# A change to a kernel

A Trainium2 kernel in raw Bass. Each change is traced through the code before it is run; then its result is given, and at the end why.

## The inputs

From the reference program:

~~~python
D_MODEL = 1024
BATCH = 1
SEQ = 256
DEPTH = 2
DEC_BATCH = 1
DEC_SEQ = 256
PAST_LEN = 128
GRID_W = 64
N_MIXERS = 2
N_RWKV = (DEPTH + 1) // 2
N_ATTN = DEPTH // 2
RW_HEAD = 64
RW_HEADS = D_MODEL // RW_HEAD
LORA_W = 64
LORA_A = 64
LORA_V = 32
LORA_G = 128
GN_EPS = 64e-5
AT_HEAD = 128
AT_QH = D_MODEL // AT_HEAD
AT_KVH = 2
AT_GROUP = AT_QH // AT_KVH
Q_BLOCK = 128
ROPE_THETA = 10000.0
D_FF = 2816
NORM_EPS = 1e-6
F32 = jnp.float32
kernel_name = 'hybrid_rwkv7_axial_gqa_encoder'
_drawn_inputs = setup_inputs
def setup_inputs(seed: int = 0) -> dict:
    key = jax.random.key(seed)
    ks = iter(jax.random.split(key, 48))
    D, F, H, N = D_MODEL, D_FF, RW_HEADS, RW_HEAD
    NR, NA = N_RWKV, N_ATTN
    def nrm(shape, scale):
        return jax.random.normal(next(ks), shape, F32) * scale
    def uni(shape, lo, hi):
        return jax.random.uniform(next(ks), shape, F32, lo, hi)
    qkv_w = (AT_QH + 2 * AT_KVH) * AT_HEAD
    return {
        'x_prompt': nrm((BATCH, SEQ, D), 1.0),
        'x_sample': nrm((DEC_BATCH, DEC_SEQ, D), 1.0),
        'c_prompt': nrm((BATCH, D), 1.0),
        'c_sample': nrm((DEC_BATCH, D), 1.0),
        'ada_w': nrm((DEPTH, D, 6 * D), 0.5 * D ** -0.5),
        'ada_b': nrm((DEPTH, 6 * D), 0.02),
        'norm_g': 1.0 + nrm((DEPTH, 4, D), 0.02),
        'rw_mu': uni((NR, 6, D), 0.0, 1.0),
        'rw_rkv': nrm((NR, 3, D, D), D ** -0.5),
        'rw_w0': uni((NR, 2, D), -6.0, -1.0),
        'rw_wA': nrm((NR, 2, D, LORA_W), D ** -0.5),
        'rw_wB': nrm((NR, 2, LORA_W, D), 0.1 * LORA_W ** -0.5),
        'rw_a0': nrm((NR, 2, D), 0.1),
        'rw_aA': nrm((NR, 2, D, LORA_A), D ** -0.5),
        'rw_aB': nrm((NR, 2, LORA_A, D), 0.1 * LORA_A ** -0.5),
        'rw_gA': nrm((NR, D, LORA_G), D ** -0.5),
        'rw_gB': nrm((NR, LORA_G, D), LORA_G ** -0.5),
        'rw_kk': 0.85 + nrm((NR, D), 0.02),
        'rw_ka': 1.0 + nrm((NR, D), 0.02),
        'rw_rk': nrm((NR, H, N), 0.1),
        'rw_lnx': jnp.stack([1.0 + nrm((NR, D), 0.02), nrm((NR, D), 0.02)], axis=1),
        'rw_o': nrm((NR, D, D), D ** -0.5),
        'rw_v0': nrm((NR - 1, D), 0.1),
        'rw_vA': nrm((NR - 1, D, LORA_V), D ** -0.5),
        'rw_vB': nrm((NR - 1, LORA_V, D), LORA_V ** -0.5),
        'at_qkv': nrm((NA, D, qkv_w), D ** -0.5),
        'at_qk_g': 1.0 + nrm((NA, 2, AT_HEAD), 0.02),
        'at_o': nrm((NA, D, D), D ** -0.5),
        'ffn_up': nrm((DEPTH, D, 2 * F), D ** -0.5),
        'ffn_conv_w': nrm((DEPTH, 3, F), 3 ** -0.5),
        'ffn_conv_b': nrm((DEPTH, F), 0.02),
        'ffn_down': nrm((DEPTH, F, D), F ** -0.5),
    }
def setup_inputs(seed=0):
    import zlib
    import numpy as np
    out = dict(_drawn_inputs(seed))
    spreads = {}
    factors = {'norm_g': 2.855,
     'rw_wA': 38.657,
     'rw_wB': 37.186,
     'rw_a0': 4.645,
     'rw_aA': 4.864,
     'rw_aB': 4.948,
     'rw_kk': 38.84,
     'rw_ka': 4.883,
     'at_qk_g': 8.0,
     'ffn_conv_b': 7.969}
    for name, (base, spread) in spreads.items():
        noise = np.random.default_rng([zlib.crc32(name.encode()), seed]).standard_normal(out[name].shape)
        drawn = base * np.exp(spread * noise) if base else spread * noise
        out[name] = __import__('jax').numpy.asarray(drawn.astype(out[name].dtype))
    for name, factor in factors.items():
        out[name] = (out[name] * factor).astype(out[name].dtype)
    return out
~~~

## The kernel

This version passes the check below. Parts that the changes do not touch are left out, as marked.

~~~python
from contextlib import ExitStack
import numpy as np
import concourse.bass as bass
from concourse import mybir
F32 = mybir.dt.float32
F32R = mybir.dt.float32r
ALU = mybir.AluOpType
ACT = mybir.ActivationFunctionType
AX_X = mybir.AxisListType.X
P = 128
D = 1024
KT = D // P
NSEQ = 2
SEQ = 256
TOK = NSEQ * SEQ
DEPTH = 2
# ... lines 17 to 19 left out
NDIR = 2
C = 64
NCH = TOK // C
# ... lines 23 to 30 left out
C_ADAB = 0
C_NORM = C_ADAB + DEPTH * 48
C_MU = C_NORM + DEPTH * 4 * KT
C_PAIR = C_MU + 6 * KT
NPP = 9
C_QKG = C_PAIR + KT * NPP
C_FFN = C_QKG + 2
NPARAM = C_FFN + DEPTH * FT * 4
K_ONES = 0
K_BLK = K_ONES + P
K_ID = K_BLK + P
K_GM = K_ID + P
K_NT = K_GM + NDIR * P
K_M1 = K_NT + NDIR * C
K_LV = K_M1 + NDIR * C
K_RES = K_LV + NDIR * LEVELS * C
K_COS = K_RES + TOK
K_SIN = K_COS + SEQ
K_EPS = K_SIN + SEQ
K_SEL = K_EPS + 2
K_EYE = K_SEL + NSEQ
NCONST = K_EYE + C
CG = 32
NCG = P // CG
def constants():
# ... lines 56 to 61 left out
    for n in range(NDIR):
        before = (i[:, None] < i[None, :]) if n == 0 else (i[:, None] > i[None, :])
# ... lines 64 to 68 left out
        t[:, K_M1 + n * C:K_M1 + (n + 1) * C] = np.tile((before.T & same(2)) | np.eye(C, dtype=bool), (2, 1))
# ... lines 70 to 79 left out
    t[:, K_COS:K_COS + SEQ] = np.tile(np.cos(ang).T, (2, 1))
# ... lines 81 to 87 left out
def encoder_trunk(nc, xT, cT, params, consts, ada_w, proj_w, lora_a, pair_w, gate_w, sel_w, rw_o, at_kv, at_q, at_o,
                  ffn_up, ffn_down, yT):
    ctx = ExitStack()
    ADA = 4
    ADA_PAIRS = KT - 2
    LATE_FIRST = ADA + ADA_PAIRS
    LATE_ROUNDS = (DEPTH * 6 * D // TOK - LATE_FIRST) // 2
    MC = TOK // P
    with ctx:
        sb = lambda name, shape: ctx.enter_context(nc.sbuf_tensor(name, shape, F32))
        sem = lambda name: ctx.enter_context(nc.semaphore(name))
        x_res = sb("x_res", [P, KT, TOK])
        pt = sb("pt", [P, NPARAM])
        ct = sb("ct", [P, NCONST])
        mod = sb("mod", [P, DEPTH * 6 * KT, NSEQ])
        gs = sb("gs", [P, KT, NSEQ])
        csil = sb("csil", [P, KT, CG])
        derived = sb("derived", [P, KT, 2])
        pcur = sb("pcur", [P, NPP + 2])
        fcur = sb("fcur", [P, 2, 4])
# ... lines 108 to 114 stand in the diff
        def view(*tensors):
            with ExitStack() as here:
                return [here.enter_context(nc.sbuf_tensor(name, shape, kind)) for name, shape, kind in tensors]
        h_pad, o_res, area = view(
            ("h_pad", [P, KT, NSEQ, SEQ + 2], F32),
            ("o_res", [P, KT, TOK], F32),
            ("area", [P, AREA], F32))
        h_lo_pad, h_hi, ff_hi, ff_lo, ffs, split_w, raw_w = view(
            ("h_lo_pad", [P, KT, NSEQ, SEQ + 2], F32R),
# ... lines 124 to 147 left out
        ps = ctx.enter_context(nc.psum_tensor("ps", [P, 8, 512], F32))
        k_all, r_all, v_all = (big[:, n * KT * TOK:(n + 1) * KT * TOK].rearrange("p (k t) -> p k t", k=KT) for n in range(3))
        projections = ((k_all, 2), (r_all, 0), (v_all, 3))
        mix_out = k_all
# ... lines 152 to 165 left out
        nt, mt, mc, xc = (part(1024).rearrange("p (n c s) -> p n c s", n=NDIR, c=NCH) for _ in range(4))
# ... lines 167 to 179 left out
        x0s = ring[:, 1, 6 * TOK:6 * TOK + 256].rearrange("p (n q i) -> p n q i", n=NDIR, q=NSEQ)
# ... lines 181 to 183 left out
        sq2 = (gm_flat[:, 0:TOK], gm_flat[:, TOK:2 * TOK])
        NTMP = 4
# ... lines 186 to 191 stand in the diff
        key_sq = tuple(area[:, BIG + 12 * 1024 + n * TOK:BIG + 12 * 1024 + (n + 1) * TOK] for n in range(4))
        x_mix = tuple(ring[:, 0, n * TOK:(n + 1) * TOK] for n in range(2))
        mix4 = tuple(ring[:, 0, n * TOK:(n + 1) * TOK] for n in range(2, 6))
        lora_w = ring[:, 1, 0:3 * D]
        arf = arn_odd
        h_lo = h_lo_pad[:, :, :, 1:SEQ + 1]
        att_hi = ff_hi[:, 0:KT, :]
        FU = NSEQ * (SEQ + 2)
        u_pad = tuple(ffs[:, n * FU:(n + 1) * FU].rearrange("p (q t) -> p q t", q=NSEQ) for n in range(2))
        conv = tuple(ffs[:, 2 * FU + n * TOK:2 * FU + (n + 1) * TOK] for n in range(2))
        out_sq = conv
        out_sum = sx[:, 0, :, :, :].rearrange("p n q i -> p (n q i)")
# ... lines 204 to 222 left out
        ones = ct[:, K_ONES:K_ONES + P]
        blk = ct[:, K_BLK:K_BLK + P]
        ident = ct[:, K_ID:K_ID + P]
        seqs = lambda ap: ap.rearrange("p (q t) -> p q t", q=NSEQ)
# ... lines 227 to 232 left out
        late_rows = tuple(sx[:, n, :, :, :].rearrange("p n q i -> p (n q i)") for n in range(2))
        chunks = lambda ap: ap.rearrange("p (c t) -> p c t", c=NCH)
# ... lines 235 to 241 stand in the diff
        all_done = sem("all_done")
# ... lines 243 to 249 stand in the diff
        proj_even, proj_odd = sem("proj_even"), sem("proj_odd")
        ada_row, ada_cols, ada_taken = sem("ada_row"), sem("ada_cols"), sem("ada_taken")
        late_in, late_done, late_row, late_cols, late_taken = (pair_of(n) for n in (
            "late_in", "late_done", "late_row", "late_cols", "late_taken"))
        sq_ready, sq_used = sem("sq_ready"), sem("sq_used")
# ... lines 255 to 260 stand in the diff
        piece_in = [sem(f"piece_in{r}") for r in range(NRAW)]
        w_hi, w_lo, w_used = sem("w_hi"), sem("w_lo"), sem("w_used")
        copied = sem("copied")
# ... lines 264 to 272 left out
        head_sum = sem("head_sum")
        kdf, kd_sum, bon_in = sem("kdf"), sem("kd_sum"), sem("bon_in")
# ... lines 275 to 281 stand in the diff
        x0_mm, x0_ev, u_mm, u_ev = (sem(n) for n in ("x0_mm", "x0_ev", "u_mm", "u_ev"))
        s_mm, s_ev, states_out = sem("s_mm"), sem("s_ev"), sem("states_out")
        y_mm, y_in = sem("y_mm"), sem("y_in")
        mean_mm, centred, dev_sq, var_mm, var_root = (sem(n) for n in (
# ... lines 286 to 292 stand in the diff
        a_tr, a_te, a_pv, a_o = sem("a_tr"), sem("a_te"), sem("a_pv"), sem("a_o")
# ... lines 294 to 302 left out
            def wait(self, n=None):
                if self.n:
                    self.eng.wait_ge(self.own, self.n if n is None else n)
# ... lines 306 to 330 left out
        def _(sp):
# ... lines 332 to 361 left out
            def mlp(l):
                def up(i, late=False):
                    for r in range(NRAW):
                        load(pieces_.n + NRAW * i + r, r, ffn_up[l, i, r], D)
                        if late and r >= 2:
                            sp.wait_ge(late_done[r - 2], i)
                            late_load(i, r - 2)
                if l == 0:
                    up(0)
                    sp.wait_ge(moving, 2 * KT)
# ... lines 372 to 381 left out
            sp.wait_ge(lora_mm, 1)
            def modulation_half(n):
                src = blocks(ada_w[ADA + n // 2])[:, :, n % 2 * 2 * P:(n % 2 + 1) * 2 * P]
                sp.dma_start(pair_blk, src).then_inc(pair_ada_in, 16)
            modulation_half(0)
            sp.dma_start(gbt[:], gate_w[0]).then_inc(gate_in, 16)
            for i in range(-2, KT):
                if i + 3 < KT:
                    sp.wait_ge(projected, 4 * (i + 3))
                    sp.dma_start(pair_cols, pair_w[i + 3]).then_inc(pair_in, 16)
                if i >= 1:
                    sp.wait_ge(gate_mm, i)
                    sp.dma_start(gbt[:], gate_w[i]).then_inc(gate_in, 16)
                for n in (2 * i, 2 * i + 1):
                    if 0 <= n < 2 * ADA_PAIRS - 1:
# ... lines 397 to 403 stand in the diff
                load(pieces_.n + m, m, at_kv[m], D)
            pieces_.add(2 * KVH)
            with sp.Fori(0, QH // 2) as i:
                for s in range(2):
                    load(pieces_.n + 2 * i + s, s, at_q[i, s], D, 2)
# ... lines 409 to 411 left out
            for k in range(0, KT, 2):
                sp.wait_ge(scaled_used, 7 * KT + k + 2)
                sp.dma_start(yT[:, k:k + 2], x_res[:, k:k + 2]).then_inc(stored, 16)
            sp.wait_ge(stored, 16 * KT // 2)
        @block.tensor
# ... lines 417 to 428 stand in the diff
                wh, wl = split_w[:, s, 0], split_w[:, s, 1]
                total = tiles if total is None else total
                for k in range(tiles):
                    if fresh:
                        pe.wait_ge(moving, moved[0] + k + 1)
                    o, t = k * P, first + k
                    mm(bank, wh[:, o:o + P], hi[:, t], start=(t == 0), stop=False)
                    mm(bank, wh[:, o:o + P], lo[:, t], start=False, stop=False)
                    last = mm(bank, wl[:, o:o + P], hi[:, t], start=False, stop=(t == total - 1))
                last.then_inc(w_used, 1)
            moved = [0]
            sums = [0]
# ... lines 441 to 447 stand in the diff
                        pe.wait_ge(copied, w.copies + 4 * i + m + 1)
# ... lines 449 to 451 left out
            def modulation(bank, blk):
                for k in range(KT):
                    g = k % NCG * CG
                    last = mm(bank[g:g + CG, :], csil[:, k, :], blk[:, k, :], start=(k < NCG), stop=(k >= KT - NCG))
                return last
            def mlp(l):
# ... lines 458 to 476 left out
                with pe.Fori(0, KT // 2) as i:
                    for s in range(2):
                        pe.wait_ge(copied, w.copies + 2 * i + s + 3)
# ... lines 480 to 487 left out
            def selected(out, rows):
                for m in range(TOK // P):
                    last = mm(out[:, 2 * m:2 * m + 2], rows[:, m * P:(m + 1) * P], ct[:, K_SEL:K_SEL + NSEQ],
                              start=True, stop=True)
                return last
            def ada(n):
                pe.wait_ge(ada_in[n], 16)
                modulation(ps[:, 1 + n, :], ada_blk[n]).then_inc(ada_done, 1)
                if n == 0:
                    pe.wait_ge(ct_in, 16)
# ... lines 498 to 504 stand in the diff
                pe.wait_ge(proj_odd if m % 2 else proj_even, j * KT // 2 + m // 2 + 1)
# ... lines 506 to 582 left out
            def group_mean(b):
# ... lines 584 to 586 left out
                mm(ps[:, 6, :], blk, o_res[:, b, :], start=True, stop=True).then_inc(mean_mm, 1)
# ... lines 588 to 594 left out
            def system(q):
                if q:
                    pe.wait_ge(tr_in, 5 * q)
# ... lines 598 to 604 left out
            def first_factors(q):
                pe.wait_ge(ident_in, q + 1)
                for c in range(NCH):
# ... lines 608 to 614 stand in the diff
                        swapped = mm(ps[a:b, 5, o], ident[lo:hi, lo:hi], xc[lo:hi, 1, c, :], start=True, stop=True)
                        last = mm(ps[lo:hi, 3, o], xc[lo:hi, 1, c, :], ident[lo:hi, lo:hi], start=True, stop=True)
# ... lines 617 to 650 left out
            def grams(q):
                for g in range(6):
                    bank = (4, 5, 2, 3)[g % 4]
# ... lines 654 to 670 left out
            def transposed(q, groups):
                for g in groups:
                    bank = (2, 3, 4, 5, 1)[g]
# ... lines 674 to 677 left out
                    for c in range(NCH):
                        for lo, hi in halves:
                            src = (kbn[q % 2][lo:hi, g // 2, c, (g % 2) * C:(g % 2 + 1) * C] if g < 4
# ... lines 681 to 698 left out
            def solved(p, j):
# ... lines 700 to 705 left out
                if j < CPS - 1:
                    for n, q in lanes:
                        c = chunk(n, q, j)
                        for lo, hi in halves:
                            o = ps[lo:hi, 0, 256 + (2 * n + q) * C:256 + (2 * n + q + 1) * C]
                            mm(o, kb[lo:hi, n, 0, c, :], vt[lo:hi, c, :], start=(n == q == 0), stop=False, skip_group_check=True)
                            if j > 0:
                                mm(o, ident[lo:hi, lo:hi], states[lo:hi, j, n, q, :], start=False, stop=False,
                                   skip_group_check=True)
                    from_values(p, j + 1)
            def next_state(p, j):
                pe.wait_ge(u_ev, CPS * p + j + 1)
                for n, q in lanes:
                    for lo, hi in halves:
                        last = mm(ps[lo:hi, 0, 256 + (2 * n + q) * C:256 + (2 * n + q + 1) * C],
                                  kb[lo:hi, n, 1, chunk(n, q, j), :], ut[lo:hi, j, n, q, :], start=False, stop=True,
                                  skip_group_check=True)
                last.then_inc(s_mm, 1)
            def outputs(p):
# ... lines 725 to 732 left out
                for n in range(NDIR):
                    for c in range(NCH):
                        for lo, hi in halves:
                            mm(ps[lo:hi, 0, c * C:(c + 1) * C], vt[lo:hi, c, :], gk[lo:hi, n, c, C:P], start=False, stop=False,
                               skip_group_check=True)
# ... lines 738 to 905 left out
            norm_sums()
# ... lines 907 to 909 left out
        def _(act):
            A = nc.scalar.activation
# ... lines 912 to 917 stand in the diff
                    if base + k >= 2:
                        act.wait_ge(sq_used, base + k - 1)
                    if norms[0]:
# ... lines 921 to 927 stand in the diff
                act.wait_ge(out_sq_added, outs[0] * KT + k + 1)
                A(out_sq[slot], bank, ACT.Square).then_inc(out_sq_in, 1)
# ... lines 930 to 936 stand in the diff
                for k in range(KT):
                    act.wait_ge(scaled, base + k + 1)
                    for q in range(NSEQ):
                        last = A(h_in[:, k, q, :], tmp4[k % NTMP][:, q * SEQ:(q + 1) * SEQ], ACT.Identity,
                                 scale=gs[:, k, q:q + 1], bias=mod[:, (6 * l + shift) * KT + k, q:q + 1])
                    last.then_inc(scaled_used, 1)
                    if split is not None and k % 2:
                        act.wait_ge(scaled_used, (norms[0] - 1) * KT + k + 1)
                        A(seqs(split[:, k, :]), h_in[:, k], ACT.Copy).then_inc(h_high_odd, 1)
# ... lines 946 to 948 left out
            def high(n, r, count, cols=D):
# ... lines 950 to 952 left out
                A(split_w[:, r % 2, 0, 0:cols], raw_w[:, r, 0:cols], ACT.Copy).then_inc(w_hi, 1)
            def high_input(finished, before):
                for k in range(KT):
                    act.wait_ge(finished, before + k + 1)
                    A(o_hi[:, k, :], o_res[:, k, :], ACT.Copy).then_inc(h_high, 1)
            def square():
# ... lines 959 to 965 stand in the diff
                def late_columns(i, s):
                    m = TOK // P
                    act.wait_ge(late_cols[s], i + 1)
                    A(mod[:, bass.ds(m * (LATE_FIRST + s) + 2 * m * i, m), :],
                      ps[:, 6 + s, 0:2 * m].rearrange("p (m q) -> p m q", m=m), ACT.Copy).then_inc(late_taken[s], 1)
                def up_round(i, cols, late=False):
                    for s in range(2):
# ... lines 973 to 979 left out
                        A(conv[s], ps[:, 2 * s, :], ACT.Identity, scale=fcur[:, s, 1:2],
                          bias=fcur[:, s, 3:4]).then_inc(u_ready, 1)
# ... lines 982 to 984 left out
                        for x in range(2):
                            if late and s == 0:
                                act.wait_ge(late_done[x], i + 1)
                                A(late_rows[x], ps[:, 6 + x, :], ACT.Copy).then_inc(late_row[x], 1)
                            elif late:
                                late_columns(i, x)
                def down_round(i, ahead):
                    for s in range(2):
                        for h in range(2):
                            n = w.n + NRAW * i + 2 * s + h
# ... lines 995 to 1001 stand in the diff
                if l == 0:
                    with act.Fori(0, LATE_ROUNDS) as i:
                        up_round(i, D, True)
                with act.Fori(LATE_ROUNDS if l == 0 else 0, FT // 2 - 1) as i:
# ... lines 1006 to 1012 stand in the diff
            act.wait_ge(c_in, 16)
            A(csil[:], csil[:], ACT.Silu).then_inc(c_ready, 1)
            def project_out(j):
                for m in range(0, KT, 2):
                    act.wait_ge(proj_mm, j * KT + m + 1)
                    A(projections[j][0][:, m, :], ps[:, m, :], ACT.Copy).then_inc(proj_even, 1)
            def columns_out(count, bank, first):
                act.wait_ge(ada_cols, count)
                A(mod[:, bass.ds(MC * first, MC), :], ps[:, bank, 0:2 * MC].rearrange("p (m q) -> p m q", m=MC),
                  ACT.Copy).then_inc(ada_taken, 1)
            def ada(n):
                act.wait_ge(ada_done, n + 1)
                A(ada_rows[n], ps[:, 1 + n, :], ACT.Copy).then_inc(ada_row, 1)
            ada(0)
            act.wait_ge(x_in, 16)
# ... lines 1028 to 1033 left out
            def affine(k):
                if k == 0:
                    act.wait_ge(gains_in, 1)
                act.wait_ge(scaled, k + 1)
                for q in range(NSEQ):
                    last = A(h_in[:, k, q, :], tmp4[k % NTMP][:, q * SEQ:(q + 1) * SEQ], ACT.Identity,
                             scale=gs[:, k, q:q + 1], bias=mod[:, k, q:q + 1])
                last.then_inc(scaled_used, 1)
# ... lines 1042 to 1057 left out
            for m in range(KT):
                if m >= 4:
                    act.wait_ge(key_sq_used, m - 3)
                A(key_sq[m % 4], k_all[:, m, :], ACT.Square,
                  scale=pt[:, C_PAIR + NPP * m + 4:C_PAIR + NPP * m + 5]).then_inc(key_sq_in, 1)
# ... lines 1063 to 1202 left out
            def root_of(n, s):
                act.wait_ge(a_ss, n + 1)
                A(q_root[s], ps[:, 2 + s, 0:8].rearrange("p (b x) -> p b x", x=2)[:, :, 0], ACT.Sqrt, scale=float(D // AH),
                  bias=ct[:, K_EPS:K_EPS + 1]).then_inc(a_rt, 1)
# ... lines 1207 to 1222 left out
            def heads(j, ahead):
                for s in range(2):
# ... lines 1225 to 1227 left out
                    for b in range(4):
                        last = A(prob[:, b, :], ps[:, 4 + b // 2, (b % 2) * SEQ:(b % 2 + 1) * SEQ], ACT.Exp,
                                 scale=q_scale[s][:, b:b + 1], bias=stat[:, 4 + b:5 + b], accum_out=stat[:, 8 + b:9 + b])
# ... lines 1231 to 1257 left out
        def _(dve):
            own = Own(dve, dve_own)
            V = nc.vector
            norms, posts, others = [0], [0], [0]
            def gains(l, norm, part_, pre):
                g = pt[:, C_NORM + (4 * l + norm) * KT:C_NORM + (4 * l + norm + 1) * KT].unsqueeze(2).broadcast_to([P, KT, NSEQ])
# ... lines 1264 to 1272 stand in the diff
                highs[odd] += 1
                dve.wait_ge(s, highs[odd])
                V.tensor_tensor(lo, src, hi.bitcast(F32), ALU.subtract).then_inc(moving, 1)
            def biases(lo, hi):
                b = pt[:, C_ADAB + lo:C_ADAB + hi].unsqueeze(2).broadcast_to([P, hi - lo, NSEQ])
                if hi <= LATE_FIRST * MC:
                    dve.wait_ge(ada_taken, hi // MC)
                else:
                    for s in range(2):
# ... lines 1282 to 1297 stand in the diff
                    for k in range(KT - 2, KT):
                        low_input(h_in[:, k], h_lo[:, k], seqs(hi[:, k, :]), k % 2)
                norms[0] += 1
            outs = [0]
            def add_output_squares():
                own.wait()
                own(V.memset(out_sum, 0.0))
                for k in range(KT):
                    dve.wait_ge(out_sq_in, outs[0] * KT + k + 1)
                    own.wait()
                    if k:
# ... lines 1309 to 1318 stand in the diff
                for k in range(KT):
# ... lines 1320 to 1334 stand in the diff
                with dve.Fori(0, FT // 2) as i:
                    for s in range(2):
                        own.wait()
                        V.tensor_copy(fcur[:, s, :], pt[:, bass.ds(C_FFN + 4 * (l * FT + s) + 8 * i, 4)]).then_inc(fcols, 1)
                    for s in range(2):
                        dve.wait_ge(u_ready, l * FT + 2 * i + s + 1)
                        own.wait()
                        own(V.scalar_tensor_tensor(seqs(conv[s]), u_pad[s][:, :, 0:SEQ], fcur[:, s, 0:1], seqs(conv[s]),
# ... lines 1343 to 1359 left out
            dve.sem_inc(copied, NRAW)
# ... lines 1361 to 1365 left out
            dve.wait_ge(x_in, 16)
            pair_tab = pt[:, C_PAIR:C_PAIR + KT * NPP].rearrange("p (k n) -> p k n", n=NPP)
            own.wait()
            own(V.tensor_scalar(derived[:, :, 0:1], pair_tab[:, :, 4:5], -1.0, None, ALU.mult))
# ... lines 1370 to 1376 stand in the diff
                V.tensor_tensor(tmp4[k % NTMP], x_res[:, k, :], rs, ALU.mult).then_inc(scaled, 1)
            own.wait()
            for k in range(NTMP):
                normed(k)
            biases(0, ADA * MC)
            gains(0, 0, 1, True)
            own.wait()
            dve.sem_inc(gains_in, 1)
            norms[0] += 1
            mu = lambda n, k: pt[:, C_MU + n * KT + k:C_MU + n * KT + k + 1]
# ... lines 1387 to 1399 left out
            for k in range(KT):
                hk = h_pad[:, k]
                dve.wait_ge(scaled_used, k + 1)
# ... lines 1403 to 1511 left out
            def solution(p, j):
                dve.wait_ge(u_mm, CPS * p + j + 1)
                V.tensor_copy(ut[:, j], ps[:, 1, 0:256].rearrange("p (n q i) -> p n q i", n=NDIR, q=NSEQ)).then_inc(u_ev, 1)
            def state(p, j):
                dve.wait_ge(s_mm, (CPS - 1) * p + j + 1)
                V.tensor_tensor(states[:, j + 1], ps[:, 0, 256:512].rearrange("p (n q i) -> p n q i", n=NDIR, q=NSEQ),
                                pend[:, p % 2, :, :, j:j + 1].broadcast_to([P, NDIR, NSEQ, C]), ALU.mult).then_inc(s_ev, 1)
            def stage(i):
                p, q, r, b = i, i + 1, i + 2, i - 1
                scans, solves, prepares, norms_ = 0 <= p < KT, 0 <= q < KT, 1 <= r < KT, 0 <= b < KT
                if solves:
                    eight = lambda ap: ap.unsqueeze(1).broadcast_to([P, NCH, C])
                    dve.wait_ge(sys, 2 * q + 1)
                    V.tensor_tensor(nt[:, 0], chunks(ps[:, 2, :]), eight(ct[:, K_NT:K_NT + C]), ALU.mult).then_inc(sys_in, 1)
                    dve.wait_ge(sys, 2 * q + 2)
                    own(V.tensor_tensor(nt[:, 1], chunks(ps[:, 3, :]), eight(ct[:, K_NT + C:K_NT + 2 * C]), ALU.mult))
# ... lines 1528 to 1534 stand in the diff
                    pair_columns(r)
# ... lines 1536 to 1542 left out
                for l in range(LEVELS):
                    if solves:
                        for n in range(NDIR):
# ... lines 1546 to 1548 left out
                            V.tensor_tensor(xc[:, n, :, :], chunks(ps[:, 4 + n, :]), msk, ALU.mult).then_inc(xev[n], 1)
# ... lines 1550 to 1591 left out
                if solves:
                    for g in range(6):
                        dve.wait_ge(gram, 6 * q + g + 1)
                        n, x = (g // 2, g % 2) if g < 4 else (g - 4, 0)
                        bank = (4, 5, 2, 3)[g % 4]
# ... lines 1597 to 1600 left out
                        else:
                            msk = ct[:, K_GM + n * P + C:K_GM + (n + 1) * P].unsqueeze(1).broadcast_to([P, NCH, C])
                            V.tensor_tensor(gb[:, n, :, :], chunks(ps[:, bank, :]), msk, ALU.mult).then_inc(gram_in, 1)
# ... lines 1604 to 1608 left out
            products(0, 0)
            products(0, 1)
# ... lines 1611 to 1627 stand in the diff
                own.wait()
                own(V.tensor_tensor(seqs(swp[x])[0:C], seqs(raw[x])[C:P], sinb[C:P], ALU.mult))
# ... lines 1630 to 1641 left out
            def normalise(x, dst, n):
# ... lines 1643 to 1645 left out
                V.tensor_tensor(dst, rot[x], ars[x], ALU.mult).then_inc(a_q, 1)
# ... lines 1647 to 1652 left out
            def heads(j, ahead):
# ... lines 1654 to 1671 left out
                for s in range(2):
# ... lines 1673 to 1675 left out
                    V.tensor_copy(o_res[:, h, :], ps[:, s, :]).then_inc(a_o, 1)
                own.wait()
            own.loop_start()
            with dve.Fori(0, 2) as j:
                heads(j, True)
# ... lines 1681 to 1694 stand in the diff
            G = nc.gpsimd
            norms = [0]
            posts = [0]
            def u_pads():
                for s in range(2):
                    G.memset(u_pad[s][:, :, 0:1], 0.0)
                    G.memset(u_pad[s][:, :, SEQ + 1:SEQ + 2], 0.0)
            def high_input(hi):
                for k in range(0, KT, 2):
                    pool.wait_ge(scaled_used, norms[0] * KT + k + 1)
# ... lines 1705 to 1728 left out
            def post_norm(src):
                posts[0] += 1
                pool.wait_ge(rstd, posts[0])
                base = norms[0] * KT
                for k in range(KT):
                    if k in OWN_PRODUCTS:
                        continue
                    if base + k >= NTMP:
                        pool.wait_ge(scaled_used, base + k - NTMP + 1)
                    G.tensor_tensor(tmp4[k % NTMP], src[:, k, :], rs, ALU.mult).then_inc(out_scaled, 1)
                norms[0] += 1
            G.memset(h_pad[:, :, :, 0:1], 0.0)
            G.memset(h_pad[:, :, :, SEQ + 1:SEQ + 2], 0.0).then_inc(pads_in, 1)
            norms[0] += 1
            for n in range(3 * KT):
                pool.wait_ge(proj_hi, n + 1)
                G.tensor_tensor(split_p[:, n % 2, 1], raw_p[:, n % NRAW, :], split_p[:, n % 2, 0].bitcast(F32),
# ... lines 1746 to 1752 stand in the diff
                m1 = ct[:, K_M1:K_M1 + C].unsqueeze(1).broadcast_to([P, NCH, C])
                G.tensor_tensor(mt[:, 0], nt[:, 0], m1, ALU.mult).then_inc(ident_in, 1)
# ... lines 1755 to 1806 left out
def kernel(x_prompt, x_sample, c_prompt, c_sample, ada_w, ada_b, norm_g, rw_mu, rw_rkv, rw_w0, rw_wA, rw_wB,
# ... lines 1808 to 1813 left out
    xT = x.transpose(2, 0, 1).reshape(KT, P, TOK).transpose(1, 0, 2)
# ... lines 1815 to 1837 left out
    first = [tiles(arr(w)[0].transpose(1, 0, 2).reshape(D, P))[0].reshape(P, D) for w in (rw_wA, rw_aA)]
# ... lines 1839 to 1862 left out
~~~

## The check

Each version is built for the chip and then run in the instruction-level simulator with its race detector on. The run must end, and the outputs must be finite and agree with the reference within bounds. A version can fail by a data race, a semaphore race, a deadlock, NaN or inf, wrong values, a read of memory that it has not written, or a refusal by the build. The simulator fills memory that was never written with NaN and refuses most reads of bytes that still belong to an earlier tile. The race detector takes semaphore waits and drains, with what follows from them, as order. Queue order serves between TensorE's matmuls and transposes, except in the row-tile case below; on another engine it does not order a compute instruction's write after an earlier compute instruction's read, whatever the distance. It also counts as data races, when nothing orders them, two engines on one PSUM bank and 32-partition quadrant, reads included; two matmuls from different row tiles of one tiling mode into one bank and quadrant; and two Pool instructions in which different Q7 cores both read or both write the same 16 partitions, the cores being counted from each operand's start partition. A wait on an engine's compute instruction covers its earlier compute instructions. Most reads of SBUF or PSUM bytes last written under another tensor's name are refused, padding included.

## Change 1, to the kernel above

~~~diff
--- before.py
+++ after.py
@@ -108,7 +108,8 @@
         sx = sb("sx", [P, 2, NDIR, NSEQ, P])
         pend = sb("pend", [P, 2, NDIR, NSEQ, CPS])
         gbt = sb("gbt", [P, P])
-        warm = sb("warm", [P, 4])
+        warm = sb("warm", [P, 8])
+        roots = warm[:, 4:8]
         SLOT, PIECE, NRAW = 27 * P, D_FF // 2, 4
         BIG, SCAN = 3 * KT * TOK, 15 * 1024
         AREA = BIG + SCAN + 2 * SLOT + 3 * TOK
@@ -186,6 +187,7 @@
         tmp4 = tuple(gm_flat[:, n * TOK:(n + 1) * TOK] for n in (2, 3, 5, 7))
         rs = gm_flat[:, 4 * TOK:5 * TOK]
         hsum = gm_flat[:, 6 * TOK:7 * TOK]
+        diag = hsum
         mixb = kb_flat
         pair_cols = ring[:, 0, 24 * P:27 * P]
         head_sel = area[:, BIG + 14 * 1024 + 256:BIG + 14 * 1024 + 768]
@@ -235,7 +237,7 @@
         pc = lambda n: pcur[:, n:n + 1]
         halves = ((0, C), (C, P))
         across = ((0, C, C, P), (C, P, 0, C))
-        OWN_PRODUCTS = (0, 3, 6)
+        OWN_PRODUCTS = (0, 1, 4)
         pair_of = lambda name: [sem(f"{name}{n}") for n in range(2)]
         c_in, ct_in, x_in, pt_in = sem("c_in"), sem("ct_in"), sem("x_in"), sem("pt_in")
         c_ready, pads_in = sem("c_ready"), sem("pads_in")
@@ -243,7 +245,7 @@
         dve_own, pool_own = sem("dve_own"), sem("pool_own")
         pe_tick, act_tick, dve_tick, pool_tick = sem("pe_tick"), sem("act_tick"), sem("dve_tick"), sem("pool_tick")
         ada_in = [sem(f"ada_in{n}") for n in range(ADA)]
-        pair_ada_in, ada_done, gains_in = sem("pair_ada_in"), sem("ada_done"), sem("gains_in")
+        pair_ada_in, ada_done = sem("pair_ada_in"), sem("ada_done")
         proj_in = [sem(f"proj_in{r}") for r in range(NRAW)]
         proj_hi, proj_lo, proj_used, proj_mm = sem("proj_hi"), sem("proj_lo"), sem("proj_used"), sem("proj_mm")
         x_mixed, x_high, x_low = sem("x_mixed"), sem("x_high"), sem("x_low")
@@ -255,6 +257,7 @@
         out_sq_in, out_sq_added = sem("out_sq_in"), sem("out_sq_added")
         out_sum_mm = sem("out_sum_mm")
         root, rstd = sem("root"), sem("rstd")
+        diag_in, spread_mm, gains_in = sem("diag_in"), sem("spread_mm"), sem("gains_in")
         scaled, out_scaled = sem("scaled"), sem("out_scaled")
         scaled_used = sem("scaled_used")
         h_high, h_high_odd, moving = sem("h_high"), sem("h_high_odd"), sem("moving")
@@ -275,7 +278,7 @@
         scanned, cum, expd = sem("scanned"), sem("cum"), sem("expd")
         prod, prep = sem("prod"), sem("prep")
         sys, sys_in, gram, gram_in = sem("sys"), sem("sys_in"), sem("gram"), sem("gram_in")
-        tr, tr_in, ident_in, ident_back = sem("tr"), sem("tr_in"), sem("ident_in"), sem("ident_back")
+        tr, tr_in, ident_in = sem("tr"), sem("tr_in"), sem("ident_in")
         side_mm, side_in = sem("side_mm"), sem("side_in")
         xmm, xev, mmm, mev = (pair_of(n) for n in ("xmm", "xev", "mmm", "mev"))
         tmm, tev, fmm, fev = (pair_of(n) for n in ("tmm", "tev", "fmm", "fev"))
@@ -286,7 +289,6 @@
             "mean_mm", "centred", "dev_sq", "var_mm", "var_root"))
         dev_inv, y_scaled = sem("dev_inv"), sem("y_scaled")
         gate_in, gate_mm, gated = sem("gate_in"), sem("gate_mm"), sem("gated")
-        x_back = sem("x_back")
         a_ev, a_ss, a_rt, a_q = sem("a_ev"), sem("a_ss"), sem("a_rt"), sem("a_q")
         v_tr, v_in = sem("v_tr"), sem("v_in")
         a_sc, a_mx, a_ex, a_p = sem("a_sc"), sem("a_mx"), sem("a_ex"), sem("a_p")
@@ -397,7 +399,7 @@
                         sp.wait_ge(ada_done, ADA + n + 1)
                         modulation_half(n + 1)
             square(rw_o, False)
-            sp.dma_start(x_res[:], xT).then_inc(x_back, 16)
+            sp.dma_start(x_res[:], xT).then_inc(x_in, 16)
             late_load(0, 0)
             mlp(0)
             for m in range(2 * KVH):
@@ -417,12 +419,28 @@
         def _(pe):
             mm, tp = nc.tensor.matmul, nc.tensor.transpose
             norms = [0]
+            spreads = [0]
+            def first_norm_sums():
+                for k in range(KT):
+                    pe.wait_ge(sq_ready, k + 1)
+                    mm(ps[:, 0, :], ones, sq2[k % 2], start=(k == 0), stop=(k == KT - 1)).then_inc(sq_used, 1)
+                norms[0] += 1
+            def token_sums(bank, squares, first, final):
+                for b in range(4):
+                    last = mm(ps[:, bank, 2 * b:2 * b + 2], squares[:, b * P:(b + 1) * P], ones[:, 0:2],
+                              start=(first and b == 0), stop=final, skip_group_check=True)
+                return last
+            def spread(bank):
+                spreads[0] += 1
+                pe.wait_ge(diag_in, spreads[0])
+                mm(ps[:, bank, :], ones, diag, start=True, stop=True).then_inc(spread_mm, 1)
             def norm_sums():
                 base = norms[0] * KT
                 for k in range(KT):
                     pe.wait_ge(sq_ready, base + k + 1)
-                    mm(ps[:, 0, :], ones, sq2[k % 2], start=(k == 0), stop=(k == KT - 1)).then_inc(sq_used, 1)
+                    token_sums(0, sq2[k % 2], k == 0, k == KT - 1).then_inc(sq_used, 1)
                 norms[0] += 1
+                spread(5)
             w = Pieces()
             def piece(n, s, bank, hi, lo, tiles, first=0, total=None, fresh=False):
                 pe.wait_ge(w_lo, n + 1)
@@ -441,7 +459,8 @@
             def output_sum():
                 sums[0] += 1
                 pe.wait_ge(out_sq_added, 2 + sums[0] * KT)
-                mm(ps[:, 7, :], ones, out_sum, start=True, stop=True).then_inc(out_sum_mm, 1)
+                token_sums(7, out_sum, True, True).then_inc(out_sum_mm, 1)
+                spread(6)
             def square(hi, lo):
                 with pe.Fori(0, 2) as i:
                     for m in range(NRAW):
@@ -498,7 +517,7 @@
                 pe.wait_ge(ada_row, n + 1)
                 selected(ps[:, (5, 6, 7, 1)[n], :], ada_rows[n]).then_inc(ada_cols, 1)
             ada(0)
-            norm_sums()
+            first_norm_sums()
             for n in range(1, ADA):
                 ada(n)
             def evicted(j, m):
@@ -608,7 +627,7 @@
                     for lo, hi in halves:
                         last = mm(ps[lo:hi, 2, c * C:(c + 1) * C], mt[lo:hi, 0, c, :], ident[lo:hi, lo:hi], start=True, stop=True)
                 last.then_inc(mmm[0], 1)
-                pe.wait_ge(ident_back, q + 1)
+                pe.wait_ge(sys_in, 2 * q + 2)
                 for c in range(NCH):
                     o = slice(c * C, (c + 1) * C)
                     for lo, hi, a, b in across:
@@ -912,6 +931,14 @@
             norms = [0]
             gq, gk = pt[:, C_QKG:C_QKG + 1], pt[:, C_QKG + 1:C_QKG + 2]
             pres, outs = [0], [0]
+            def token_roots(bank):
+                A(roots, ps[:, bank, 0:8].rearrange("p (b x) -> p b x", x=2)[:, :, 0], ACT.Sqrt,
+                  bias=ct[:, K_EPS:K_EPS + 1]).then_inc(root, 1)
+            def gained(dst, bank, k):
+                act.wait_ge(gains_in, outs[0] + 2)
+                for q in range(NSEQ):
+                    last = A(dst[:, k, q * SEQ:(q + 1) * SEQ], bank[:, q * SEQ:(q + 1) * SEQ], ACT.Identity, scale=gs[:, k, q:q + 1])
+                last.then_inc(copied, 1)
             def norm_squares():
                 base = pres[0] * KT
                 for k in range(KT):
@@ -921,7 +948,10 @@
                         act.wait_ge(scaled_used, (norms[0] - 1) * KT + k + 1)
                     A(sq2[k % 2], x_res[:, k, :], ACT.Square).then_inc(sq_ready, 1)
                 act.wait_ge(sq_used, base + KT)
-                A(rs, ps[:, 0, :], ACT.Sqrt, bias=ct[:, K_EPS:K_EPS + 1]).then_inc(root, 1)
+                if pres[0]:
+                    token_roots(0)
+                else:
+                    A(rs, ps[:, 0, :], ACT.Sqrt, bias=ct[:, K_EPS:K_EPS + 1]).then_inc(root, 1)
                 norms[0] += 1
                 pres[0] += 1
             def output_squares(k, slot, bank):
@@ -930,7 +960,9 @@
             def output_root():
                 outs[0] += 1
                 act.wait_ge(out_sum_mm, outs[0])
-                A(rs, ps[:, 7, :], ACT.Sqrt, bias=ct[:, K_EPS:K_EPS + 1]).then_inc(root, 1)
+                token_roots(7)
+                act.wait_ge(spread_mm, 2 * outs[0] - 1)
+                A(rs, ps[:, 6, :], ACT.Copy).then_inc(rstd, 1)
                 norms[0] += 1
             def norm_affine(l, shift, split=None):
                 base = (pres[0] - 1) * KT
@@ -959,7 +991,7 @@
                 for m in range(KT):
                     used(w.n + m)
                     output_squares(m, m % 2, ps[:, m % NRAW, :])
-                    A(mix_out[:, m, :], ps[:, m % NRAW, :], ACT.Copy).then_inc(copied, 1)
+                    gained(mix_out, ps[:, m % NRAW, :], m)
                     high(w.n + m + 2, (m + 2) % NRAW, w.slot[(m + 2) % NRAW] + (m + 2) // NRAW)
                 w.add(KT)
             def mlp(l, last_mlp):
@@ -995,7 +1027,7 @@
                             used(n)
                             if h == 1:
                                 output_squares(2 * i + s, s, ps[:, 4 + s, :])
-                                A(o_res[:, bass.ds(2 * i + s, 1), :], ps[:, 4 + s:5 + s, :], ACT.Copy).then_inc(copied, 1)
+                                gained(o_res, ps[:, 4 + s, :], 2 * i + s)
                             r = (2 * s + h + 2) % NRAW
                             if s == 0 or ahead:
                                 high(n + 2, r, w.slot[r] + i + s, D if s == 1 and ahead == D else PIECE)
@@ -1006,7 +1038,7 @@
                     up_round(i, D)
                 up_round(FT // 2 - 1, PIECE)
                 w.add(2 * FT)
-                with act.Fori(0, KT // 2 - 1) as i:
+                for i in range(KT // 2 - 1):
                     down_round(i, PIECE)
                 down_round(KT // 2 - 1, 0 if last_mlp else D)
                 w.add(2 * KT)
@@ -1264,9 +1296,21 @@
                 m = mod[:, (6 * l + part_) * KT:(6 * l + part_ + 1) * KT, :]
                 own.wait()
                 own(V.scalar_tensor_tensor(gs[:], m, 1.0 if pre else 0.0, g, ALU.add, ALU.mult))
+            spreads = [0]
             def inverse_root():
                 dve.wait_ge(root, norms[0] + 1)
-                return V.reciprocal(rs, rs)
+                own.wait()
+                own(V.reciprocal(roots, roots))
+                own.wait()
+                V.scalar_tensor_tensor(diag.rearrange("p (b t) -> p b t", b=4), ident.unsqueeze(1).broadcast_to([P, 4, P]), float(D),
+                                       roots.unsqueeze(2).broadcast_to([P, 4, P]), ALU.mult, ALU.mult).then_inc(diag_in, 1)
+                spreads[0] += 1
+                dve.wait_ge(spread_mm, spreads[0])
+            def output_gains(l, norm, part_):
+                g = pt[:, C_NORM + (4 * l + norm) * KT:C_NORM + (4 * l + norm + 1) * KT].unsqueeze(2).broadcast_to([P, KT, NSEQ])
+                m = mod[:, (6 * l + part_) * KT:(6 * l + part_ + 1) * KT, :]
+                own.wait()
+                V.tensor_tensor(gs[:], m, g, ALU.mult).then_inc(gains_in, 1)
             highs = [0, 0]
             def low_input(src, lo, hi, odd=0):
                 s = h_high_odd if odd else h_high
@@ -1282,16 +1326,14 @@
                         dve.wait_ge(late_taken[s], 1 + LATE_ROUNDS)
                 own(V.tensor_tensor(mod[:, lo:hi, :], mod[:, lo:hi, :], b, ALU.add))
             def pre_norm(l, norm, scale_part, hi=None):
-                own.wait()
-                own(inverse_root())
                 gains(l, norm, scale_part, True)
-                own.wait()
+                inverse_root()
                 base = norms[0] * KT
                 for k in range(KT):
                     if base + k >= NTMP:
                         dve.wait_ge(scaled_used, base + k - NTMP + 1)
                     own.wait()
-                    V.tensor_tensor(tmp4[k % NTMP], x_res[:, k, :], rs, ALU.mult).then_inc(scaled, 1)
+                    V.tensor_tensor(tmp4[k % NTMP], x_res[:, k, :], ps[:, 5, :], ALU.mult).then_inc(scaled, 1)
                     if hi is not None and k >= 2:
                         low_input(h_in[:, k - 2], h_lo[:, k - 2], seqs(hi[:, k - 2, :]), k % 2)
                 if hi is not None:
@@ -1309,10 +1351,8 @@
                         dve.wait_ge(out_sq_added, 2 + outs[0] * KT + k)
                     V.tensor_tensor(out_sum, out_sum, out_sq[k % 2], ALU.add).then_inc(out_sq_added, 1)
                 outs[0] += 1
-            def post_norm(l, norm, gate_part, src):
-                gains(l, norm, gate_part, False)
-                own.wait()
-                inverse_root().then_inc(rstd, 1)
+            def post_norm(src):
+                inverse_root()
                 posts[0] += 1
                 dve.wait_ge(rstd, posts[0])
                 base = norms[0] * KT
@@ -1320,15 +1360,11 @@
                     if k in OWN_PRODUCTS:
                         dve.wait_ge(scaled_used, base + k - NTMP + 1)
                         own(V.tensor_tensor(tmp4[k % NTMP], src[:, k, :], rs, ALU.mult))
+                        own.wait()
                     else:
                         others[0] += 1
                         dve.wait_ge(out_scaled, others[0])
-                    for q in range(NSEQ):
-                        xs = x_res[:, k, q * SEQ:(q + 1) * SEQ]
-                        own.wait()
-                        last = V.scalar_tensor_tensor(xs, tmp4[k % NTMP][:, q * SEQ:(q + 1) * SEQ], gs[:, k, q:q + 1], xs,
-                                                      ALU.mult, ALU.add)
-                    last.then_inc(scaled_used, 1)
+                    V.tensor_tensor(x_res[:, k, :], x_res[:, k, :], tmp4[k % NTMP], ALU.add).then_inc(scaled_used, 1)
                 norms[0] += 1
             def mlp(l):
                 own.loop_start()
@@ -1370,7 +1406,8 @@
             own.wait()
             own(V.tensor_scalar(derived[:, :, 1:2], pair_tab[:, :, 5:6], -1.0, 1.0, ALU.mult, ALU.add))
             own.wait()
-            own(inverse_root())
+            dve.wait_ge(root, 1)
+            own(V.reciprocal(rs, rs))
             def normed(k):
                 if k >= NTMP:
                     dve.wait_ge(scaled_used, k - NTMP + 1)
@@ -1528,7 +1565,7 @@
                     own.wait()
                     own(V.tensor_tensor(nt[:, 1], nt[:, 1], eight(ct[:, K_EYE:K_EYE + C]), ALU.add))
                     own.wait()
-                    V.tensor_tensor(xc[:, 1], nt[:, 1], eight(ct[:, K_M1 + C:K_M1 + 2 * C]), ALU.mult).then_inc(ident_back, 1)
+                    V.tensor_tensor(xc[:, 1], nt[:, 1], eight(ct[:, K_M1 + C:K_M1 + 2 * C]), ALU.mult).then_inc(sys_in, 1)
                 if q == 0:
                     bonus(0, 1)
                 if prepares:
@@ -1611,17 +1648,19 @@
             bonus(0, 0)
             for i in range(-1, KT + 1):
                 stage(i)
+            biases(ADA * MC, LATE_FIRST * MC)
+            output_gains(0, 1, 2)
             for k in range(KT):
                 low_input(o_res[:, k, :], o_lo[:, k, :], o_hi[:, k, :])
             add_output_squares()
-            biases(ADA * MC, LATE_FIRST * MC)
-            dve.wait_ge(x_back, 16)
-            post_norm(0, 1, 2, mix_out)
+            dve.wait_ge(x_in, 32)
+            post_norm(mix_out)
             pre_norm(0, 2, 4, h_hi)
             mlp(0)
             biases(LATE_FIRST * MC, DEPTH * 6 * KT)
+            output_gains(0, 3, 5)
             add_output_squares()
-            post_norm(0, 3, 5, o_res)
+            post_norm(o_res)
             pre_norm(1, 0, 1, att_hi)
             def rotate(x, n, query=False):
                 dve.wait_ge(a_ev, n + 1)
@@ -1681,14 +1720,16 @@
                 own.loop_end()
             heads(2, True)
             heads(3, False)
+            output_gains(1, 1, 2)
             for k in range(KT):
                 low_input(o_res[:, k, :], o_lo[:, k, :], o_hi[:, k, :])
             add_output_squares()
-            post_norm(1, 1, 2, mix_out)
+            post_norm(mix_out)
             pre_norm(1, 2, 4, h_hi)
             mlp(1)
+            output_gains(1, 3, 5)
             add_output_squares()
-            post_norm(1, 3, 5, o_res)
+            post_norm(o_res)
         @block.gpsimd
         def _(pool):
             own = Own(pool, pool_own)
@@ -1746,7 +1787,7 @@
                                 ALU.subtract).then_inc(proj_lo, 1)
             barrier(pool)
             def ident(q):
-                pool.wait_ge(sys_in, q + 1)
+                pool.wait_ge(sys_in, 2 * q + 1)
                 one = ct[:, K_EYE:K_EYE + C].unsqueeze(1).broadcast_to([P, NCH, C])
                 own(G.tensor_tensor(nt[:, 0], nt[:, 0], one, ALU.add))
                 own.wait()
~~~

### Trace

1. Hunks in order.
- `warm` grows from 4 to 8 columns and `roots = warm[:, 4:8]`. `diag = hsum` (gm_flat slot 6). `OWN_PRODUCTS` becomes (0, 1, 4).
- `gains_in` is redeclared; `diag_in` and `spread_mm` are new; `ident_back` and `x_back` are gone.
- SP: the reload of `x_res` raises `x_in`.
- PE: `first_norm_sums` (bank 0), `token_sums` (columns 0:8 of bank 0 or 7), `spread` (bank 5 or 6). `first_factors` waits `sys_in >= 2q+2`.
- ACT: `token_roots`, `gained`, a split `norm_squares`; `output_root` copies bank 6 to `rs` and raises `rstd`; the down loop is unrolled.
- DVE: a new `inverse_root`, `output_gains`, `pre_norm` reading bank 5, `post_norm` with a plain add, the second `sys_in`, reordered calls.
- Pool: `ident` waits `2q+1`.

2. Space. `area` is 36096 floats, 144384 B; with `x_res`, `h_pad`, `o_res` that is 193664 B. With FT=22, and LEVELS=5 (its line is left out; 6 would exceed the limit before the change), `pt` is 1832, `ct` 10512, `sx` 4096, `csil` 1024, `mod` 768, `gbt` 512, `pend` 128 (CPS=4), `gs` 64, `derived` 64, `pcur` 44, `fcur` 32, new `warm` 32. The total is 212772 B against about 208 KiB. Padding each tensor to 32 B adds about 60 B, so it fits. Lines using `warm` are left out; whether one takes all its columns is not visible.

3. Is the normalisation arithmetic right? `root_of` uses `scale=float(D // AH)` on sums through `ones`, so `ones` holds 1/D. `token_sums` makes out[t, 2b] = mean square of token 128b+t. `token_roots` takes columns 0, 2, 4, 6. After the reciprocal, diag[p, b, t] = ident·1024·roots[p, b], and `ones` contracts it to roots[t, b] on every partition. The gain moves from the final add into `gained`; out·g·rs is unchanged, and `output_squares` still squares the raw bank.

4. PSUM bits in `token_sums`: `start=(first and b == 0)`. At k=0, b=0 clears the whole bank's bits in four quadrants; b=1..3 write disjoint columns whose bits are clear, so they overwrite; k=1..7 add. The Trainium skill's PSUM page gives exactly this idiom: the start flag only on the first matmul in the bank, with disjoint columns. `output_sum` has one round. Only written columns are read.

5. Operands. `gained` is an Identity from PSUM to SBUF with a `[P,1]` scale, like the existing affine less the bias. `tmp4 = x_res * ps[:, 5, :]` has one PSUM input on VectorE, which is allowed. The diag instruction has two SBUF inputs starting at partition 0.

6. Counts of `root`, `spread_mm`, `diag_in`. The first norm raises root to 1. The first `post_norm` has norms=1 and waits 2, supplied by `token_roots(7)`; the following `pre_norm` waits 3. Spreads alternate post 1, pre 2, post 3, pre 4, post 5, pre 6, post 7. ACT waits `2 * outs[0] - 1` = 1, 3, 5, 7. All match.

7. Does this ring of waits lock? ACT `token_roots(7)` raises root, DVE writes diag, PE spreads to bank 6, ACT copies `rs` and raises `rstd`, DVE and Pool proceed. PE sits in `spread(6)` meanwhile, and none of the four needs later PE work. In layer 0 DVE also needs `x_in >= 32`; SP issues that after `square(rw_o, False)`, whose pieces PE has already used.

8. Could `gained` wait on a DVE that is waiting on ACT? `gains_in` is 1 after the first norm. Layer 0 `output_gains(0, 1, 2)` makes 2, and ACT waits `outs[0] + 2` = 2; then 3, 4, 5. Each `output_gains` precedes `add_output_squares`, so DVE needs no output square first. `biases(ADA * MC, LATE_FIRST * MC)` now comes before `low_input` and needs `ada_taken >= 10`. The ACT call sites are left out, but `square` contains no `columns_out`, and earlier ACT work does not need these low parts.

9. Is `gs` overwritten early? `pre_norm` now runs `gains` before waiting for its own root. The last `gs` readers are the eight `gained` calls, which precede `token_roots(7)` on ACT; DVE has waited for that root and for `rstd`. The opposite direction: `output_gains(0, 3, 5)` follows affine k=7, because DVE's k=7 `low_input` waited `h_high_odd`, raised by ACT after the affine. `att_hi` behaves the same way before `output_gains(1, 1, 2)`.

10. `post_norm` products. DVE takes k=0, 1, 4 and Pool k=2, 3, 5, 6, 7: five `out_scaled` per norm on both sides. For base 8: k=0 waits 5, k=1 waits 6, Pool k=2 waits 7, k=3 waits 8, k=4 waits 9 (DVE's add of k=0), Pool k=5..7 wait 10, 11, 12. No wait points forward. The product is followed by `own.wait()` before the add, as a same-engine read after write needs; Pool's is followed by `out_scaled`. Dropping the other `own.wait()` leaves no dependence: `x_res` slices differ by k, and their older writes are ordered through ACT's `scaled_used` waits and root.

11. `rs`, `roots`, `diag` reuse. `rstd` from ACT covers the earlier `gained` writes for Pool and DVE. ACT's next `rs` write comes after it waited `scaled_used` of the adds, which themselves follow Pool's products. For pre-norms, ACT waited `spread_mm` of the previous post, so diag had already read `roots`. DVE rewrites diag only after the previous `spread_mm`. Slot 6 lies between `tmp4` slots 5 and 7, same tensor, freshly written before each read.

12. Banks 5 and 6. DVE reads bank 5 eight times in `pre_norm` while PE may begin the next pieces as `moving` rises. MLP up products are evicted from `ps[:, 2 * s, :]`, late modulation from 6 and 7, and down uses 4 and 5 only after the up rounds. First key/value piece banks are left out. PE writes bank 6 again only after `norm_sums`, whose `sq_ready` follows ACT's copy to `rs`. Bank 5's earlier ACT evictions precede the squares PE waits for.

13. Merged semaphores. DVE raises `sys_in` at nt[:, 0], then at xc[:, 1] with own waits between: values 2q+1, 2q+2. For q=0 Pool waits 1, PE 2; for q=7, 15 and 16. PE's bank 3 write still follows nt[:, 1]'s eviction. `x_in` goes 16 then 32; the second DMA follows `lora_mm` and the whole scan, so the waits for 16 are past. Any further `sys_in` wait would be in lines left out.

14. Unrolling. `i` runs 0..2 plus a final 3, so k=0..7 and `gs[:, k, ...]` has static indices. The final call already used an integer. `copied` rises once per tile, on the second half.

15. No printed line gives a fault. The riskiest new access is DVE's bank 5 read, closed on entry by `dve.wait_ge(spread_mm, spreads[0])` and on exit by the next PE use lying behind `moving`. What remains is unseen use of `warm`, slot 6 and the attention banks. The forecast is a pass.

Verdict before the run: it passes the check (chance of passing: 82 in 100).

### Result

The version passed the check. It also gave the right result on a Trainium2 chip.

## Why change 1 passed

A near version failed with a data race:

~~~text
PsumBankConflict: PSUM bank conflict (core 0): DVE READ(ps) and the earlier Activation READ(ps) both use PSUM bank 6, partitions 0-31, and nothing orders them: the earlier instruction is Activation instruction #499 and engine DVE is only synchronized with Activation instructions through #498.
Prior Instruction I-12018 : ACT Activation wait:S[spread_mm]>=1 out=[dt.float32@area_set+18432:[[36096, 128], [1, 512]]] in=[dt.float32@ps_set+3072:[[4096, 128], [1, 512]], 0, 1, 0] func=ActivationFunctionType.Copy  update:S[rstd]++1
[cut]
~~~

From that version to this one:

~~~diff
--- before.py
+++ after.py
@@ -1354,9 +1354,11 @@
             def post_norm(src):
                 inverse_root()
+                posts[0] += 1
+                dve.wait_ge(rstd, posts[0])
                 base = norms[0] * KT
                 for k in range(KT):
                     if k in OWN_PRODUCTS:
                         dve.wait_ge(scaled_used, base + k - NTMP + 1)
-                        own(V.tensor_tensor(tmp4[k % NTMP], src[:, k, :], ps[:, 6, :], ALU.mult))
+                        own(V.tensor_tensor(tmp4[k % NTMP], src[:, k, :], rs, ALU.mult))
                         own.wait()
                     else:
~~~

The place most easily broken is the start of `post_norm`. One `spread(6)` raises `spread_mm`, and that count releases two engines: ACT for `A(rs, ps[:, 6, :], ACT.Copy)`, and DVE at the end of `inverse_root`.

The near version let DVE go straight on to multiply by `ps[:, 6, :]`. Its message shows the ACT Copy waiting `S[spread_mm]>=1` and reading bank 6, while DVE was synchronized only through ACT instruction #498, one before the Copy. That earlier one is likely `token_roots(7)`, whose `root` DVE waits for. Both accesses are reads, yet the check counts them. The PSUM page of the Trainium skill agrees: a ScalarE read with a VectorE read on one bank and quadrant raised `PSUM_COLLISION`. The near version on a chip: not run.

Here `dve.wait_ge(rstd, posts[0])` puts DVE behind the Copy that raises `rstd`, and its products read `rs` in SBUF. ACT is then bank 6's only reader in `post_norm`. The wait is also what orders DVE's read of `rs` after the Copy's write, and Pool waits `rstd` too.

In `pre_norm` the spread goes to bank 5, which DVE alone reads there, after `spread_mm`.

The trace in hindsight. The forecast was right. Step 7 decided it: ACT copies `rs` and raises `rstd`, and then "DVE and Pool proceed". Step 11 adds what that wait covers. The recounts hold: 212772 B, seven spreads with ACT waits 1, 3, 5, 7, and `gains_in` 2 to 5.

The trace ranked DVE's bank 5 read as riskiest; the near run puts the sharper hazard at bank 6, between DVE and ACT. Steps 2, 7, 8, 12 and 13 rested partly on left-out lines: the `LEVELS` value, other uses of `warm`, the SP loads, ACT call sites, the attention banks and further `sys_in` waits. The simulator and chip passes show no failure from these.

To carry over. When a PSUM result is released to two engines by one semaphore, check that their accesses to that bank are ordered with each other, reads included. A wait on the producing matmul orders neither reader against the other.
